# Modulated block with decay-weighted heads, long convolution and gated feed-forward network

A Trainium2 kernel in Tile, and a series of changes to it. Each change is traced through the code, then its result is given.

The kernel normalises and modulates a 512-token input, passes it through a long convolution and four gated heads, merges the two paths, and ends with a gated feed-forward network and a final norm. The large products take three matmuls over high and low halves, mostly through `mm3`; `split` and code like it make the halves on the scalar and vector engines. Weights and activations live in rings of tagged tiles, such as `big`, `s2`, `wh`/`wl` and `K`, while `x1d`, `gmd` and other DRAM tiles carry results from one phase to the next. From section 2 on, the modulation vectors in `modT` are made a block at a time by the generator `ada_later`, which `background` and `steps` advance between other work. The framework inserts the semaphores and grants ring slots; `issue_after` and `behind` only fix the issue order.

## The inputs

The reference program's inputs, by name, type and shape:

~~~text
x: float32 [1, 512, 1024]
c: float32 [1, 1024]
ctx: float32 [1, 256, 1024]
c_ctx: float32 [1024]
w_ada: float32 [1, 1024, 6144]
b_ada: float32 [1, 6144]
norm1_g: float32 [1, 1024]
w_in: float32 [1, 1024, 9232]
b_in: float32 [1, 9232]
kq_conv_w: float32 [1, 3, 2048]
kq_conv_b: float32 [1, 2048]
m_norm_g: float32 [1, 1024]
hy_conv_w: float32 [1, 3, 3072]
hy_conv_b: float32 [1, 3072]
hy_w1: float32 [1, 33, 64]
hy_b1: float32 [1, 64]
hy_w2: float32 [1, 64, 64]
hy_b2: float32 [1, 64]
hy_w3: float32 [1, 64, 64]
hy_b3: float32 [1, 64]
hy_w4: float32 [1, 64, 4096]
hy_freq: float32 [1, 64]
hy_decay: float32 [1, 2, 2, 1024]
hy_skip: float32 [1, 2, 1024]
w_pm: float32 [1, 1024, 1024]
w_ph: float32 [1, 1024, 1024]
w_out: float32 [1, 1024, 1024]
norm2_g: float32 [1, 1024]
ffn_w1: float32 [1, 1024, 2816]
ffn_w3: float32 [1, 1024, 2816]
ffn_w2: float32 [1, 2816, 1024]
final_g: float32 [1024]
~~~

## The kernel

This version passes the check below. Parts that the changes do not touch are left out, as marked.

~~~python
import math
from contextlib import contextmanager
import numpy as np
import concourse.bass as bass
import concourse.tile as tile
from concourse import mybir
F32 = mybir.dt.float32
F32R = mybir.dt.float32r
AF = mybir.ActivationFunctionType
ALU = mybir.AluOpType
PSUM = bass.MemoryType.PSUM
DRAM = bass.MemoryType.DRAM
D = 1024
SEQ = 512
CTX = 256
ROW = 64
NH = 4
DH = 256
DFF = 2816
KT = D // 128
FT = DFF // 128
EPS = 1e-6
NEG = -1e30
EMB = 33
SCRATCH = 8192
FW = 64
OFF_K, OFF_V, OFF_G, OFF_Q = 0, 1024, 2048, 2064
OFF_O = OFF_Q + D
OFF_H = OFF_O + D
OFF_GM = OFF_H + 3 * D
OFF_GH = OFF_GM + D
TWO_PI_HI = 6.28125
TWO_PI_LO = 2.0 * math.pi - 6.28125
MAGIC = 12582912.0
PI_IN = 3.1415925
VECS = [("cc", (KT, 2)), ("negt", (4,)), ("bin", (64,)), ("convw", (40, 3)), ("convb", (40,)), ("bada", (48, 2)),
# ... lines 37 to 75 left out
    def feat(x):
        t = x.shape[0]
        return x.T.reshape(KT, 128, t).transpose(1, 0, 2)
    def cols(v):
        return v.reshape(-1, 128).T
    def ftiles(w):
        k, f = w.shape
        return w.reshape(k // 128, 128, f // 128, 128).transpose(2, 1, 0, 3)
# ... lines 84 to 109 left out
    def two(w):
        r, k = w.shape
        o = np.zeros((2, r, 2, k), np.float32)
        o[0, :, 0] = o[1, :, 1] = w
        return o.reshape(2 * r, 2 * k)
# ... lines 115 to 140 left out
def build(nc, tc, I, out, dbg=None):
    from contextlib import ExitStack
    st = ExitStack()
    def pool(name, bufs=1, space=None, **kw):
        if space is not None:
            kw["space"] = space
        return tc.tile_pool(name=name, bufs=bufs, **kw)
    P0 = st.enter_context(pool("p0"))
    PW = st.enter_context(pool("pw"))
    psG = st.enter_context(pool("psg", 4, PSUM))
    psH = st.enter_context(pool("psh", 4, PSUM))
    PD = st.enter_context(pool("pd", 1, DRAM))
# ... lines 153 to 156 left out
    PR = [0]
    BUFS = {"hb": 6, "K": 2, "cx2": 2, "wr": 4, "dx": 6, "dy": 6, "st": 3, "s2": 6, "big": 16, "uh": 2, "ul": 2, "hTh": 8, "hTl": 8, "wa": 4}
    HOME = {}
    def T(p, shape, dt=F32, tag=None, bufs=None):
        uid[0] += 1
        p = HOME.get(tag, p)
        bufs = BUFS.get(tag, bufs)
        kw = {} if bufs is None else {"bufs": bufs}
        nm = f"{tag or 't'}_{uid[0]}"
        return p.tile(list(shape), dt, tag=tag or nm, name=nm, **kw)
    tails = []
    NQ, XA, AH, AQ, W0 = 4, (False, False), (2, 2), 2, (3, 0)
    def place(p, *tags):
        for tag, shape in tags:
            T(p, shape, F32, tag, 1)
    def bank(p=None):
        return T(p or psH, [128, 512], F32, "bank")
    def dump(name, ap):
        if dbg is not None and name in dbg:
            dma(dbg[name], ap)
    def load(p, key, shape, tag=None, src=None):
        t = T(p, shape, F32, tag or key)
        dma(t[:], I[key] if src is None else src)
        return t
    def split(hi, lo, x):
        act.activation(hi, x, AF.Copy)
        dve.tensor_sub(lo, x, hi.bitcast(F32))
    def store_halves(x, hi, dst):
        act.activation(hi.bitcast(F32R), x, AF.Copy)
        dve.tensor_sub(x.bitcast(F32R), x, hi)
        store(dst[0], hi)
        store(dst[1], x)
    def load_halves(hi, lo, src):
        gp.dma_start(hi, src[0].bitcast(F32R))
        gp.dma_start(lo, src[1].bitcast(F32R))
    def both(t, *at):
        return [t[(slice(None), i) + at] for i in range(2)]
    def mm3(o, wh, wl, xh, xl, first, last):
        pe.matmul(o, wh, xh, start=first, stop=False)
        pe.matmul(o, wh, xl, start=False, stop=False)
        return pe.matmul(o, wl, xh, start=False, stop=last)
    WMAX = 1088
# ... lines 199 to 203 left out
        def view(t):
            v = t[:, :n]
            return v if len(shape) == 2 else v.rearrange("p (a b) -> p a b", a=shape[1])
# ... lines 207 to 235 left out
    FT_K, FT_Q, FT_O, FT_H, FT_GM, FT_GH = 0, 8, 16, 24, 48, 56
    CV_K, CV_Q, CV_H = 0, 8, 16
# ... lines 238 to 253 left out
    raws = []
    def ada_slots(p, half):
        def rows(tag, n=2):
            return [T(p, [128, 512], F32, tag)[:] for _ in range(n)]
# ... lines 258 to 267 left out
        return slots
    def ada_load(p, half, slots):
        units = {}
        for kp in range(KT // 2):
# ... lines 272 to 279 left out
        return units
    def ada_first(p, half, units, tag):
        ps = bank()
        for k in range(KT):
# ... lines 284 to 304 left out
        def wada(j):
            w = T(PW, [128, WMAX], F32, "wr")[:, :D]
            dma(w, I["wada"][j])
            return w
# ... lines 309 to 320 left out
    def ada_row():
        th = T(PW, [128, WMAX], F32, "wr")[:, :D]
        dma(crow[:], I["crow"].broadcast_to([128, D]))
        act.activation(th, crow[:], AF.Tanh, scale=0.5)
        dve.tensor_scalar_mul(crow[:], crow[:], 0.5)
        dve.scalar_tensor_tensor(crow[:], th, 1.0, crow[:], op0=ALU.add, op1=ALU.mult)
    def rms_bcast(sums, nblk, pbank, p, tag):
        v = T(PW, [128, 8], F32, "rv", 2)
        for i, c in enumerate(sums if isinstance(sums, list) else [sums]):
            dve.tensor_scalar(v[:, i : i + c.shape[-1]], c, 1.0 / D, EPS, op0=ALU.mult, op1=ALU.add)
        r = T(PW, [128, 8], F32, "rr", 2)
        gp.tensor_tensor(r[:, :nblk], v[:, :nblk], negh[:, :nblk], op=ALU.pow)
        for b in range(nblk):
            pe.matmul(pbank[:, 128 * b : 128 * b + 128], r[:, b : b + 1].broadcast_to([128, 128]), ident, start=True, stop=True)
# ... lines 335 to 345 left out
    def filter_network(p, net):
        zT, w1, w2 = net[: 2 * EMB, :256], net[: 2 * EMB, 256:384], net[:, 384:512]
        w3, vec = net[:, 512:768].rearrange("p (a b) -> p a b", a=2), net[:, 768:772]
        F = T(p, [128, 4, SEQ], F32, "hb")
# ... lines 350 to 375 left out
    def spectrum_load(p, o, c):
        dec, skip = spectrum_vectors(p, o, c)
        act.activation(dec[:], dec[:], AF.Abs)
        return dec, skip, wsplit(I["hw4"][o, c].rearrange("p f n -> p (f n)"), [128, 512])
    def spectrum_vectors(p, o, c):
        dec = T(p, [128, 512], F32, "fd", 1)
        dma(dec[:], I["hdec"][o, c].rearrange("a f n -> a (f n)").broadcast_to([128, 512]))
        skip = T(p, [1, 256], F32, "fs", 1)
        dma(skip[:], I["hskip"][o, c])
        return dec, skip
    def filter_spectrum(p, pk, stack, negt, tabs, o, c, loaded):
# ... lines 387 to 407 left out
        def acc(o_, terms):
            for i, (t, s, r) in enumerate(terms):
                mm3(o_, th[:, t], tl[:, t], sh[:, s, r], sl[:, s, r], i == 0, i == len(terms) - 1)
        def cosr(r):
            return 2 * r
        def nsin(r):
            return 2 * r + 1
# ... lines 415 to 431 left out
        K = T(pk, [128, 2, 4, 256], F32, "K")
# ... lines 433 to 436 left out
    def long_conv(p, uh, ul, K, tabs, inv, mid, lag):
        th, tl = tabs
        ih, il = inv
        F = [None] * 4
        ee = T(p, [128, 4, 2, 256], F32, "hb")
        flat = ee[:].rearrange("p e r n -> p e (r n)")
        for a, b in ((0, 2), (1, 3)):
            F = []
# ... lines 445 to 453 left out
        X = T(p, [128, 2, 4, 256], F32, "hb")
# ... lines 455 to 466 left out
        Y = T(p, [128, 2, 4, 256], F32, "hb")
        dve.tensor_sub(Y[:, 0], t1[:, 0], t1[:, 1])
        dve.tensor_add(Y[:, 1], t2[:, 0], t2[:, 1])
        PM = T(p, [128, 2, 2, 2, 256], F32, "hb")
        dve.tensor_add(PM[:, 0], Y[:, :, 0:2], Y[:, :, 2:4])
        dve.tensor_sub(PM[:, 1], Y[:, :, 0:2], Y[:, :, 2:4])
        G = T(p, [128, 4, 2, 256], F32, "hb")
        P_, R_ = PM[:, 0, :, 0], PM[:, 0, :, 1]
        M_, S_ = PM[:, 1, :, 0], PM[:, 1, :, 1]
# ... lines 476 to 495 left out
        return ys
    def gemm(ps, wh, wl, xh, xl, n, ks=range(KT)):
        for k in ks:
            m = mm3(ps[:, :n], wh[:, k], wl[:, k], xh[k][:, :n], xl[k][:, :n], k == 0, k == KT - 1)
        tails.append(m.ins)
    def behind(lag=0):
        return tc.issue_after(tails[-1 - lag])
    def conv3_late(p, b, n, row, cv, tag):
        cb = T(p, [128, 512], F32, tag)
        act.activation(cb[:, :n], b, AF.Identity, bias=convb[:, cv : cv + 1], scale=convw[:, cv, 1:2])
        taps3(cb, b, n, row, cv)
        return cb
    def taps3(cb, pb, n, row, cv):
        c3 = cb[:, :n].rearrange("p (r t) -> p r t", t=row)
        p3 = pb[:, :n].rearrange("p (r t) -> p r t", t=row)
        w0, w2 = convw[:, cv, 0:1], convw[:, cv, 2:3]
        dve.scalar_tensor_tensor(c3[:, :, 1:], p3[:, :, :-1], w0, c3[:, :, 1:], op0=ALU.mult, op1=ALU.add)
        dve.scalar_tensor_tensor(c3[:, :, :-1], p3[:, :, 1:], w2, c3[:, :, :-1], op0=ALU.mult, op1=ALU.add)
    def conv3(p, ps, n, row, ft, cv, tag, keep=None):
        with tc.high_priority(PR[0]):
            pb = T(p, [128, 512], F32, tag)
            cb = T(p, [128, 512], F32, keep or tag)
            act.activation(cb[:, :n], ps[:, :n], AF.Identity, bias=convm["b"][:, cv : cv + 1], scale=convw[:, cv, 1:2])
            act.activation(pb[:, :n], ps[:, :n], AF.Identity, bias=bin_[:, ft : ft + 1])
            taps3(cb, pb, n, row, cv)
        return cb
    def hy_tile(p, hT, which, i, tag, keep=None):
        ft = FT_H + 8 * which + i
        wh, wl = wsplit(I["win"][ft], [128, KT, 128])
        ps = bank(psG)
        gemm(ps, wh, wl, hT[0], hT[1], SEQ)
        return conv3(p, ps, SEQ, ROW, ft, CV_H + 8 * which + i, tag, keep)
    def to_tokens(cv):
        ps = bank()
        v = cv[:].rearrange("p (m r) -> p r m", r=4)
        for r in range(4):
            pe.transpose(ps[:, 128 * r : 128 * r + 128], v[:, r], ident)
        return ps[:].rearrange("p (r n) -> p r n", r=4)
# ... lines 534 to 546 left out
    NV = 258
    def v_weights(h):
        w = 272 if h == 0 else 256
        parts = []
        for kh in range(2):
            src = [(I["wv"][h, kh], slice(0, 256))]
            if h == 0:
                src.append((I["wg"][kh], slice(256, 272)))
            parts.append(wsplit(src, [128, 4, w]))
        return parts
# ... lines 557 to 584 left out
    def silu2(p, c, n, dst):
        with tc.high_priority(PR[0]):
            th = T(p, [128, 512], F32, "s2")
            act.activation(th[:, :n], c[:, :n], AF.Tanh, scale=0.5)
            dve.scalar_tensor_tensor(th[:, :n], th[:, :n], 1.0, c[:, :n], op0=ALU.add, op1=ALU.mult)
            store(dst, th[:, :n])
# ... lines 591 to 599 left out
    def q_tile(p, i):
        wh, wl = wsplit(I["win"][FT_Q + i], [128, KT, 128])
        ps = bank(psG)
        gemm(ps, wh, wl, hT[0], hT[1], SEQ)
        c = conv3(p, ps, SEQ, ROW, FT_Q + i, CV_Q + i, "s2")
        silu2(p, c, SEQ, qd[:, i])
    def q_late(p, i):
        c = conv3_late(p, qb[i], SEQ, ROW, CV_Q + i, "s2")
        silu2(p, c, SEQ, qd[:, i])
    def gate_tile(p, ft, dst, tag="s2"):
        wh, wl = wsplit(I["win"][ft], [128, KT, 128])
        ps = bank(psG)
        gemm(ps, wh, wl, hT[0], hT[1], SEQ)
        with tc.high_priority(PR[0]):
            g = T(p, [128, SEQ], F32, tag)
            act.activation(g[:], ps[:], AF.Tanh, bias=bhalf[:, ft : ft + 1], scale=0.5)
            store(dst, g[:])
    G = {}
    def gate_math(p):
# ... lines 619 to 652 left out
        L = ps[:, 0:48].rearrange("p (b d h) -> p b d h", b=6, d=2)
# ... lines 654 to 660 left out
        LF, B = lb[:, 0], lb[:, 1]
# ... lines 662 to 707 left out
        R = S([14, 2, 4], "rt")
# ... lines 709 to 750 left out
    PIECE = (
# ... lines 752 to 754 left out
    def parts(dt=F32):
        return T(PM_, [128, 10, 128], dt, "dy"), T(PM_, [128, 8, 128], dt, "dx")
    def piece(w, d, s):
        t0, n, i, off = PIECE[d][s]
        return w[i][:, off : off + n]
    def decay(h, d):
        w = parts()
        rr = G["rr"]
        def rows(q, n, masked=False):
            ps = bank()
            s_ = sel[:, 8 * q + 4 * d + h : 8 * q + 4 * d + h + 1].broadcast_to([128, 128])
            pe.matmul(ps[:, :n], s_, rr[:, :n], start=True, stop=not masked)
            if masked:
                pe.matmul(ps[:, :n], identr[:], mask[:, d : d + 1].broadcast_to([128, 4, 128]), start=False, stop=True)
            return ps
        def put(s, b0, n, ps, c0, bias):
            act.activation(
                piece(w, d, s)[:, b0 : b0 + n], ps[:, c0 : c0 + 128 * n].rearrange("p (a b) -> p a b", a=n), AF.Exp, bias=bias
            )
# ... lines 774 to 784 left out
        return w
    def staged(src, n, hi, lo, a=None):
        t = T(PW, [128, WMAX], F32, "wr")[:, :n]
        if a:
            t = t.rearrange("p (a b) -> p a b", a=a)
        dma(t, src)
        split(hi, lo, t)
# ... lines 792 to 811 left out
    def last_of(traced):
        ends = {i.engine: i for i in traced if i.engine in (nc.vector.engine, nc.scalar.engine)}
        return list(ends.values())
    @contextmanager
    def issued_behind(ends):
        with ExitStack() as stack:
            for i in ends:
                stack.enter_context(tc.issue_after(i))
            yield
# ... lines 821 to 833 left out
    def halves(Dm):
        wh, wl = parts(F32R), parts(F32R)
        for i in (1, 0):
            split(wh[i][:], wl[i][:], Dm[i][:])
        return wh, wl
# ... lines 839 to 866 left out
    def head_gate(h):
        o = [T(PM_, [128, SEQ], F32, "s2") for _ in range(2)]
        for i in range(2):
            dma(o[i][:], od[:, 2 * h + i])
        return o
    def head_out(h, hs, o, keep=False):
        kept = []
        pt = [bank(), bank()]
        for t in range(4):
            for i in range(2):
                pe.transpose(pt[i][:, 128 * t : 128 * t + 128], hs[:, t, 128 * i : 128 * i + 128], ident)
        for i in range(2):
            hg = T(PM_, [128, 512], F32, "s2")
            act.activation(hg[:], pt[i][:], AF.Copy, scale=mngh[:, 2 * h + i : 2 * h + i + 1])
            dve.scalar_tensor_tensor(hg[:], o[i][:], 1.0, hg[:], op0=ALU.add, op1=ALU.mult)
            if keep:
                kept.append(hg)
            else:
                store_halves(hg[:], o[i][:], both(hmd, 2 * h + i))
        return kept
    P1 = ExitStack()
    PT = st.enter_context(pool("pt"))
    HOME.update({t: PT for t in ("hTh", "hTl", "K", "uh", "ul", "s2")})
    amod = T(P0, [128, KT, 2], F32, "amod")
    PH = P1.enter_context(pool("ph"))
# ... lines 892 to 897 left out
    fl = T(PH, [128, 10, 128], F32R, "dfl", 1)
    def tables(key, hi, lo, n):
        for j in range(0, n, 8):
            m = min(8, n - j)
            raw = T(PW, [128, WMAX], F32, "wr")
            v = raw[:, : 128 * m].rearrange("p (a b) -> p a b", a=m)
            dma(v, I[key][:, j : j + m])
            split(hi[:, j : j + m], lo[:, j : j + m], v)
    def spectrum(o, c, loaded=None):
        return filter_spectrum(PH, PH, stack, negt, (fh, fl), o, c, loaded or spectrum_load(PH, o, c))
    xt, cxt = [], []
    network = filter_network(PH, net)
    next(network)
    xt, cxt = [], []
    sums = bank()
    ax_, ac_ = T(PH, [128, 512], F32, "s2"), T(PH, [128, 512], F32, "s2")
    for q in range(4):
        t = T(PH, [128, 2, SEQ], F32, ("uh", "ul")[q % 2])
        dma(t[:], I["xT"][:, 2 * q : 2 * q + 2])
        for j in range(2):
# ... lines 918 to 922 left out
    raws.extend(T(PW, [128, WMAX], F32, "wr") for _ in range(NQ))
    slots = [ada_slots(PH, i) for i in range(2)]
    units = [ada_load(PH, 0, slots[0])]
    ada = ada_first(PH, 0, units[0], "s2")
    def ahead(n):
        for _ in range(n):
            m = next(ada)
        return m
    for k in range(KT):
        sq_sums(ax_, xt[k], k, 4, PH, "s2", sums)
    next(network)
    ahead(AH[0])
    xb = bank()
    rms_bcast(sums[:, :4], 4, xb, PH, "s2")
    next(network)
    ahead(AH[1])
    for k in range(4):
        dve.tensor_tensor(xt[k], xt[k], xb[:], op=ALU.mult)
    early = []
    def early_split(i):
        raw, *hl = [
            v[:, :1024].rearrange("p (a b) -> p a b", a=KT) for v in (raws[i], T(PW, [128, WMAX], F32R, "wh", 4), T(PW, [128, WMAX], F32R, "wl", 4))
        ]
        first = act.activation(hl[0], raw, AF.Copy).ins
        early.append(hl)
        yield first
        dve.tensor_sub(hl[1], raw, hl[0].bitcast(F32))
    e0 = early_split(0)
    with tc.issue_after(next(e0)):
        tr, am, copy = ahead(8 - AH[0] - AH[1])
    with tc.issue_after(am):
# ... lines 954 to 958 left out
    dma(fr, I["dftf"])
    units.append(ada_load(PH, 1, slots[1]))
    t = T(PH, [128, KT, CTX], F32, "K")
    dma(t[:], I["cxT"])
    for k in range(KT):
        cxt.append(t[:, k])
    hT = ([], [])
    def modulate(x, hi, lo, k, i, on_act):
        a_, b_ = amod[:, k, i : i + 1], modT[:, 0, k, i : i + 1]
        high = act.activation(hi, x, AF.Identity, bias=b_, scale=a_).ins
        t = x if on_act else T(PH, [128, 512], F32, "s2")[:, : x.shape[-1]]
        if on_act:
            act.activation(t, x, AF.Identity, bias=b_, scale=a_)
        else:
            dve.tensor_scalar(t, x, a_, b_, op0=ALU.mult, op1=ALU.add)
        return high, dve.tensor_sub(lo, t, hi.bitcast(F32)).ins
    def modulated(p):
        for k in range(4 * p, 4 * p + 4):
            for i, t in enumerate(("hTh", "hTl")):
                hT[i].append(T(PT, [128, SEQ], F32R, t))
            low = modulate(xt[k], hT[0][k][:], hT[1][k][:], k, 0, XA[p])
        return low
    def part(i, p):
        gemm(qps[i], *early[i], *hT, SEQ, range(4 * p, 4 * p + 4))
        if p:
            act.activation(qb[i], qps[i][:], AF.Identity, bias=bin_[:, FT_Q + i : FT_Q + i + 1])
    high, low = modulated(0)
    qps = [bank(psG) for _ in range(NQ)]
    with tc.issue_after(high), tc.issue_after(low):
        list(early_split(1))
        stack = next(network)
        act.activation(dec[:], dec[:], AF.Abs)
        w4s = T(PH, [128, 2, 512], F32R, "hb")
        split(w4s[:, 0], w4s[:, 1], w4r)
        list(early_split(2))
        for k in range(4, KT):
            dve.tensor_tensor(xt[k], xt[k], xb[:], op=ALU.mult)
        list(early_split(3))
    sp0 = spectrum(*sp.pop(0), (dec, skip, (w4s[:, 0], w4s[:, 1])))
    for i in range(AQ):
        part(i, 0)
    next(sp0)
    ada = ada_first(PH, 1, units[1], "s2")
    tr, am, copy = ahead(8)
    for i in range(AQ, NQ):
        part(i, 0)
    with tc.issue_after(high), tc.issue_after(low):
        split(fh[:], fl[:], fr)
    high, low = modulated(1)
    qb = [T(PH, [128, 512], F32, "cx2")[:] for _ in range(2)]
    g = T(PH, [128, 2, 512], F32, "gx1", 1)
    qb += [g[:, 0], g[:, 1]]
    with tc.issue_after(high), tc.issue_after(low):
        part(0, 1)
        csums, cb_ = bank(), bank()
        for k in range(KT):
            sq_sums(ac_, cxt[k], k, 2, PH, "s2", csums)
        next(sp0)
        part(1, 1)
        rms_bcast(csums[:, :2], 2, cb_, PH, "s2")
        part(2, 1)
        for k in range(KT):
# ... lines 1021 to 1030 left out
    def fetch(o, c):
        K = T(PH, [128, 2, 4, 256], F32, "K")
        dma(K[:], Kd[:, o, c])
        return K
    later = ada_later(0, 3 * KT)
    def background():
        next(later, None)
    open_spectrum = []
    def next_spectrum(between=None):
        if open_spectrum:
            with behind():
                list(open_spectrum.pop())
        if between:
            between(PH)
        if sp:
            open_spectrum.append(spectrum(*sp.pop(0)))
            next(open_spectrum[0])
            next(open_spectrum[0])
    for h in range(NH):
        v_head(PH, h, v_weights(h))
# ... lines 1051 to 1062 left out
    CF = (1, 1, 0, 1, 1, 1, 1)
# ... lines 1064 to 1067 left out
    for ft, i in ((FT_GH, 1), (FT_GM, 0)):
        for k in range(KT):
            fills.append(lambda ft=ft, i=i, k=k: gate_tile(PT, ft + k, gmd[:, i, k]))
    def fill(n):
        for _ in range(n):
            if fills:
                fills.pop(0)()
    def signal(c):
        u = (T(PH, [128, 4, 256], F32R, "uh"), T(PH, [128, 4, 256], F32R, "ul"))
        g1 = T(PH, [128, 4, 256], F32, "gx1", 1)
        def finish(which, i, cv):
            sl = slice(128 * i, 128 * i + 128)
            with behind():
                tk = to_tokens(cv)
            if which == 0:
                split(u[0][:, :, sl], u[1][:, :, sl], tk)
            else:
                act.activation(g1[:, :, sl], tk, AF.Copy)
        last = None
        for which in range(2):
            for i in range(2):
                cv = hy_tile(PH, hT, which, 2 * c + i, "s2")
                if last:
                    finish(*last)
# ... lines 1092 to 1096 left out
    for c in range(4):
        u, g1 = nxt
        x2 = []
        def mid0():
            fill(BF[c][0])
            x2.extend(hy_tile(PH, hT, 2, 2 * c + i, "s2", "cx2") for i in range(2))
        def mid1():
            ahead.append(signal(c + 1) if c < 3 else None)
            fill(BF[c][1])
        ahead = []
        ys = long_conv(PH, u[0], u[1], fetch(0, c), (fh, fl), (ih, il), mid0, LAG[0])
        z = T(PH, [128, 4, 256], F32, "hb")
        v = (T(PH, [128, 4, 256], F32R, "uh"), T(PH, [128, 4, 256], F32R, "ul"))
        for q in range(2):
            qs = slice(2 * q, 2 * q + 2)
            dve.tensor_tensor(z[:, qs], ys[q][:].rearrange("p (r n) -> p r n", r=2), g1[:, qs], op=ALU.mult)
            split(v[0][:, qs], v[1][:, qs], z[:, qs])
        ys = long_conv(PH, v[0], v[1], fetch(1, c), (fh, fl), (ih, il), mid1, LAG[1])
        y2 = T(PH, [128, 4, 256], F32, "hb")
        for q in range(2):
            act.activation(y2[:, 2 * q : 2 * q + 2], ys[q][:].rearrange("p (r n) -> p r n", r=2), AF.Copy)
        fill(BF[c][2])
        if c < 3:
            nxt, end = ahead[0]
            end()
        with behind():
            for i in range(2):
# ... lines 1124 to 1127 left out
                dve.tensor_tensor(g2, ps[:].rearrange("p (r m) -> p m r", r=4), g2, op=ALU.mult)
                store_halves(x2[i][:], T(PH, [128, SEQ], F32, "s2")[:], both(hhd, 2 * c + i))
    P1.close()
    crow = T(st.enter_context(pool("pc")), [128, D], F32, "crow")
    cf = iter(CF)
    PMS = ExitStack()
    PM_ = PMS.enter_context(pool("pm", reuse_waits="tile"))
    place(PM_, ("rrow", [128, 512]), ("mask", [128, 256]), ("identr", [128, 128]), ("sel", [128, 32]), ("selr", [128, 32]),
          ("dy", [128, 1280]), ("dx", [128, 1024]))
    def reload(src, hi, lo, ks=range(KT)):
        xs = ([], [])
        for k in ks:
            xs[0].append(hi())
            xs[1].append(lo())
            load_halves(xs[0][-1][:], xs[1][-1][:], both(src, k))
        return xs
    def scr():
        return T(PT, [128, SEQ], F32, "s2")
    def slots(tag, dt=F32R):
        return lambda: T(PT, [128, SEQ], dt, tag)
    def ph_tiles():
        hh = reload(hhd, slots("hTh"), slots("hTl"))
        for d in range(KT):
            wh, wl = wsplit(I["wph"][d], [128, KT, 128])
            g = scr()
            dma(g[:], gmd[:, 1, d])
            ps = bank(psG)
            gemm(ps, wh, wl, hh[0], hh[1], SEQ)
            dve.scalar_tensor_tensor(g[:], g[:], 1.0, ps[:], op0=ALU.add, op1=ALU.mult)
            store(y2d[:, d], g[:])
            yield
    fill(next(cf))
    L = load_head(0)
    fill(next(cf))
    V = load_values(0)
    sel = T(PM_, [128, 32], F32R, "sel")
    selr = load(PM_, "sel", [128, 32], "selr")
    act.activation(sel[:], selr[:], AF.Copy)
    mask = T(PM_, [128, 2, 128], F32R, "mask")
    maskr = load(PM_, "mask", [128, 2, 128], "s2")
    act.activation(mask[:], maskr[:], AF.Copy)
    identr = T(PM_, [128, 128], F32R, "identr")
    act.activation(identr[:], ident, AF.Copy)
    target_rows()
    def steps(n):
        for _ in range(n):
            background()
    Dm = [decay(0, d) for d in range(2)]
    fill(next(cf))
    weigh(0, L[0], L[1], Dm)
    fill(next(cf))
    W = [halves(Dm[d]) for d in range(2)]
    fill(next(cf))
    ada_row()
    steps(3)
    ph = ph_tiles()
    ST = (0, 1, 1, 0)
    PHN = ((0, 1), (1, 1), (1, 1), (0, 0))
    done = []
    def beside(h, i):
        for _ in range(PHN[h][i]):
            with issued_behind(valued if i == 0 else ()):
                next(ph)
        steps(ST[h])
    def late(keep=False):
        if done:
            with behind():
                ends.extend(head_out(*done.pop(), keep))
    ends = []
    for h in range(NH):
# ... lines 1198 to 1200 left out
        if last:
            sp_ = [T(PT, [128, 2048], F32R, "K") for _ in range(2)]
            parts_ = [[v[:, 512 * j : 512 * j + 512] for j in range(4)] for v in sp_]
            for i, tag in enumerate(("uh", "ul")):
                v = T(PT, [128, 2, SEQ], F32R, tag)
                parts_[i] += [v[:, 0], v[:, 1]]
            its = [iter(v) for v in parts_]
            hm = reload(hmd, lambda: next(its[0]), lambda: next(its[1]), range(4))
        else:
            with issued_behind(weighed):
                L = load_head(h + 1)
# ... lines 1212 to 1225 left out
        else:
            V = load_values(h + 1)
            W = [halves(Dm[d]) for d in range(2)]
            beside(h, 1)
        with tc.high_priority(PR[0] if last else 0):
            head_norm(hs)
        done.append((h, hs, head_gate(h)))
    for t in ends:
        for i in range(2):
            hm[i].append(next(its[i]))
        split(hm[0][-1], hm[1][-1], t[:])
    next(ph)
    steps(1)
    next(ph)
    steps(1)
    with behind():
        ends = head_out(*done.pop(), True)
    PMS.close()
    PF = st.enter_context(pool("pf", reuse_waits="tile"))
    BUFS["big"] = 38
    g1h = T(P0, [128, KT], F32, "g1h")
    g2h = T(P0, [128, KT], F32, "g2h")
    am2 = T(P0, [128, KT], F32, "am2")
    def big(dt=F32R):
        return T(PF, [128, SEQ], dt, "big")
    def half(t, hf):
        return t[:, 256 * hf : 256 * hf + 256]
    for t in ends:
        hi, lo = big(), big()
        split(hi[:], lo[:], t[:])
        hm[0].append(hi)
        hm[1].append(lo)
    for _ in ph:
        pass
    def staged_gemms(key, xs, n, last, finish, total, each=1):
        opened = []
        for d in range(total):
            wh, wl = wsplit(I[key][d], [128, KT, 128])
            ps = bank(psG)
            if d < n:
                gemm(ps, wh, wl, *xs, SEQ, range(last))
                opened.append((ps, wh, wl))
                if d < n - 1:
                    continue
                for j, (ps, wh, wl) in enumerate(opened):
                    with behind():
                        gemm(ps, wh, wl, *xs, SEQ, range(last, KT))
                    finish(j, ps)
            else:
                gemm(ps, wh, wl, *xs, SEQ)
                finish(d, ps)
    y = ([], [])
    def merge(d, ps):
        g = scr()
        dma(g[:], gmd[:, 0, d])
        t = scr()
        dma(t[:], y2d[:, d])
        dve.scalar_tensor_tensor(g[:], g[:], 1.0, ps[:], op0=ALU.add, op1=ALU.mult)
        dve.tensor_add(g[:], g[:], t[:])
        y[0].append(big())
        y[1].append(big())
        split(y[0][-1][:], y[1][-1][:], g[:])
        steps(1)
    staged_gemms("wpm", hm, 3, 6, merge, KT)
    dve.tensor_scalar_mul(g1h[:], modT[:, 2, :, 0], 0.5)
    def out_tile(ps, n, d, g, c0, x, xo, acc):
        sl = slice(c0, c0 + n)
        dve.scalar_tensor_tensor(xo[:, sl], ps[:, :n], g[:, d : d + 1], x[:, sl], op0=ALU.mult, op1=ALU.add)
        sq = acc if d == 0 else scr()
        act.activation(sq[:, sl], xo[:, sl], AF.Square)
        if 0 < d < KT - 1:
            dve.tensor_add(acc[:, sl], acc[:, sl], sq[:, sl])
        return sq
    def half_sums(acc, sq, hf):
        cols = []
        for b in range(2):
            sl = slice(256 * hf + 128 * b, 256 * hf + 128 * b + 128)
            s_ = bank()[:, 0:1]
            pe.matmul(s_, acc[:, sl], ones[:, 0:1], start=True, stop=False)
            pe.matmul(s_, sq[:, sl], ones[:, 0:1], start=False, stop=True)
            cols.append(s_)
        return cols
    def half_rms(cols):
        rb = bank()
        rms_bcast(cols, 2, rb, PF, "s2")
        return rb
    xq = [T(PT, [128, 4, SEQ], F32, "K") for _ in range(2)]
    x1, xr = [v[:, i] for v in xq for i in range(4)], []
    acc1 = scr()
    LAST = 4
    for d in range(KT):
        xr.append(scr() if d < KT - LAST else big(F32))
        dma(xr[-1][:], I["xT"][:, d])
    def project(d, ps):
        out_tile(ps, SEQ, d, g1h, 0, xr[d], x1[d], acc1)
        store(x1d[:, d], x1[d])
        steps(2)
    staged_gemms("wout", y, 2, KT - 1, project, KT - LAST)
    dve.scalar_tensor_tensor(am2[:], modT[:, 4, :, 0], 1.0, n2g, op0=ALU.add, op1=ALU.mult)
    ws = [wsplit(I["wout"][d], [128, KT, 128]) for d in range(KT - LAST, KT)]
    h2 = ([slots("hTh")() for _ in range(KT)], [slots("hTl")() for _ in range(KT)])
    def last_tile(hf, d):
        wh, wl = ws[d - KT + LAST]
        ps = bank(psG)
        gemm(ps, wh, wl, [half(t, hf) for t in y[0]], [half(t, hf) for t in y[1]], 256)
        return out_tile(ps, 256, d, g1h, 256 * hf, xr[d], x1[d], acc1)
    scaled = [big(F32) for _ in range(KT)]
    def norm2(hf, cols):
        with behind():
            rb = half_rms(cols)
        ts = [half(t, hf) for t in scaled]
        for k in range(KT):
            m = dve.scalar_tensor_tensor(ts[k], half(x1[k], hf), am2[:, k : k + 1], rb[:, :256], op0=ALU.mult, op1=ALU.mult)
            act.activation(half(h2[0][k], hf), ts[k], AF.Identity, bias=modT[:, 3, k, 0:1])
        with tc.issue_after(m.ins):
            for k in range(KT):
                hi = half(h2[0][k], hf).bitcast(F32)
                dve.scalar_tensor_tensor(half(h2[1][k], hf), ts[k], modT[:, 3, k, 0:1], hi, op0=ALU.add, op1=ALU.subtract)
    for d in range(KT - LAST, KT):
        sq = last_tile(0, d)
    sq1 = last_tile(1, KT - LAST)
    with behind():
        cols = half_sums(acc1, sq, 0)
    sq1 = last_tile(1, KT - LAST + 1)
    norm2(0, cols)
    for d in range(KT - LAST + 2, KT):
        sq1 = last_tile(1, d)
    store(x1d[:, KT - LAST :], xq[1][:])
    def high_first(ps, wh, wl, hf):
        n = 0
        for w, x in ((wh, 0), (wl, 0), (wh, 1)):
            for k in range(KT):
                n += 1
                m = pe.matmul(ps, w[:, k], half(h2[x][k], hf), start=n == 1, stop=n == 3 * KT)
        tails.append(m.ins)
    ff, raw = ([None] * FT, [None] * FT), []
    lead = {}
    jobs = [("w1", 0), ("w3", 0), ("w1", 1), ("w3", 1)]
    wlead = [wsplit(I[n][f], [128, KT, 128]) for n, f in jobs]
    for hf in range(2):
        for (n, f), (wh, wl) in zip(jobs, wlead):
            if hf == 0:
                if len(lead) == 1:
                    with behind():
                        cols = half_sums(acc1, sq1, 1)
                if len(lead) == 2:
                    norm2(1, cols)
                lead[n, f] = bank(psG)
            high_first(half(lead[n, f], hf), wh, wl, hf)
    later = ada_later(3 * KT, 4 * KT)
    def up(n, f):
        if (n, f) in lead:
            return lead[n, f]
        wh, wl = wsplit(I[n][f], [128, KT, 128])
        ps = bank(psG)
        gemm(ps, wh, wl, h2[0], h2[1], SEQ)
        return ps
    def silu_half(a):
        t = scr()
        act.activation(t[:], a, AF.Tanh, scale=0.5)
        dve.scalar_tensor_tensor(t[:], t[:], 1.0, a, op0=ALU.add, op1=ALU.mult)
        return t
    def gated(t, b):
        raw.append(big(F32))
        dve.tensor_tensor(raw[-1][:], t[:], b, op=ALU.mult)
    def ff_split(k, hi, lo):
        split(hi, lo, raw[k][:])
        ff[0][k], ff[1][k] = hi, lo
    KH = KT // 2
    def input_sums():
        sh = modT[:, 3, :, 0]
        dsh = T(PF, [128, KH], F32, "dsh", 1)
        dve.tensor_sub(dsh[:], sh[:, KH:], sh[:, :KH])
        for k in range(KH):
            (l0, l1), (h0, h1) = ([half(scaled[j], i) for i in range(2)] for j in (k, k + KH))
            dve.tensor_sub(l0, l1, l0)
            dve.scalar_tensor_tensor(l1, h1, dsh[:, k : k + 1], l1, op0=ALU.add, op1=ALU.subtract)
            dve.scalar_tensor_tensor(h1, h1, sh[:, k + KH : k + KH + 1], l0, op0=ALU.add, op1=ALU.subtract)
            dve.scalar_tensor_tensor(h0, h0, sh[:, k + KH : k + KH + 1], h1, op0=ALU.add, op1=ALU.subtract)
        pairs = [[T(PT, [128, 2, SEQ], F32R, t) for _ in range(2)] for t in ("uh", "ul")]
        hl = [[t[:, j] for t in p for j in range(2)] for p in pairs]
        for k in range(KT):
            if k == KH:
                for x in hl:
                    x[:0] = [big()[:] for _ in range(KH)]
            k_ = (k + KH) % KT
            hi, lo = (x[k % KH] for x in hl)
            split(hi, lo, scaled[k_][:])
        return [[[x[k + k0][:, 256 * c : 256 * c + 256] for k in range(KH)] for x in hl] for k0, c in ((0, 0), (KH, 1), (0, 1), (KH, 0))]
    def weight_sums(n, f):
        H = KH * 128
        r1, r2 = (T(PW, [128, WMAX], F32, "wr") for _ in range(2))
        dma(r1[:, : 2 * H], I[n][f].rearrange("p a b -> p (a b)"))
        dma(r2[:, : 2 * H], I[n][f + 1].rearrange("p a b -> p (a b)"))
        a11, a12, a21, a22 = r1[:, :H], r1[:, H : 2 * H], r2[:, :H], r2[:, H : 2 * H]
        def pair():
            return T(PW, [128, WMAX], F32R, "wh", 4), T(PW, [128, WMAX], F32R, "wl", 4)
        p, q, u, v = pair(), pair(), pair(), pair()
        split(p[0][:, : 2 * H], p[1][:, : 2 * H], r1[:, : 2 * H])
        split(q[0][:, :H], q[1][:, :H], a22)
        dve.tensor_tensor(a11, a11, a21, op=ALU.subtract)
        dve.tensor_tensor(a21, a21, a22, op=ALU.add)
        dve.tensor_tensor(a22, a22, a11, op=ALU.subtract)
        dve.tensor_tensor(a12, a12, a22, op=ALU.subtract)
        split(u[0][:, : 2 * H], u[1][:, : 2 * H], r1[:, : 2 * H])
        split(v[0][:, : 2 * H], v[1][:, : 2 * H], r2[:, : 2 * H])
        def blocks(w, i):
            return [[t[:, H * i + 128 * k : H * i + 128 * k + 128] for k in range(KH)] for t in w]
        return dict(a11=blocks(p, 0), a12=blocks(p, 1), a22=blocks(q, 0), s3=blocks(u, 0), s4=blocks(u, 1), s1=blocks(v, 0), s2=blocks(v, 1))
    def pair_up(n, f, ts, p):
        w = weight_sums(n, f)
        b11, b21, b22 = ([[half(t, hf) for t in x[k0 : k0 + KH]] for x in h2] for k0, hf in ((0, 0), (KH, 0), (KH, 1)))
        b = [bank(p) for _ in range(4)]
        for a, x, o in (("a11", b11, half(b[0], 0)), ("a12", b21, half(b[1], 0)), ("a22", ts[3], half(b[2], 0)), ("s3", ts[2], half(b[3], 0)),
                        ("s4", b22, half(b[3], 1)), ("s1", ts[0], half(b[2], 1)), ("s2", ts[1], half(b[1], 1))):
            for k in range(KH):
                m = mm3(o, w[a][0][k], w[a][1][k], x[0][k], x[1][k], k == 0, k == KH - 1)
        tails.append(m.ins)
        c = T(PT, [128, 2048], F32, "K")[:, :1792].rearrange("p (a n) -> p a n", a=7)
        def two(t):
            return t[:].rearrange("p (a n) -> p a n", a=2)
        def twice(i):
            return c[:, i : i + 1].broadcast_to([128, 2, 256])
        act.activation(c[:, 6], half(b[0], 0), AF.Copy)
        dve.tensor_tensor(c[:, 0:5:4], two(b[1]), twice(6), op=ALU.add)
        dve.tensor_tensor(c[:, 5:7], two(b[3]), twice(4), op=ALU.add)
        dve.tensor_tensor(c[:, 2:4], two(b[2]), twice(5), op=ALU.add)
        dve.tensor_tensor(c[:, 1], half(b[2], 1), c[:, 6], op=ALU.add)
        flat = c.rearrange("p a n -> p (a n)")
        return flat[:, :512], flat[:, 512:1024]
    LEAD, EARLY = 4, 4
    for f in range(LEAD):
        pa = up("w1", f)
        pb = up("w3", f)
        gated(silu_half(pa[:]), pb[:])
        if f == 1:
            ts = input_sums()
    early = 0
    for f in range(LEAD, FT, 2):
        t = [silu_half(a) for a in pair_up("w1", f, ts, psH)]
        if f // 2 % 2 in (0,):
            b = pair_up("w3", f, ts, psG)
        else:
            b = [up("w3", f + i)[:] for i in range(2)]
        for i in range(2):
            gated(t[i], b[i])
        if early < EARLY and f > LEAD:
            ff_split(early, big()[:], big()[:])
            early += 1
    def places():
        for _ in range(KT):
            yield slots("hTh")()[:], slots("hTl")()[:]
        for _ in range(FT - EARLY - KT - 4):
            yield big()[:], big()[:]
        for _ in range(2):
            u, v = (T(PT, [128, 2, SEQ], F32R, t) for t in ("uh", "ul"))
            for j in range(2):
                yield u[:, j], v[:, j]
    free = places()
    x1.clear()
    xq = [T(PT, [128, 4, SEQ], F32, "K") for _ in range(2)]
    acc2 = scr()
    def last_norm(hf, sq):
        rb = half_rms(half_sums(acc2, sq, hf))
        r2 = rb[:, :256].rearrange("p (a n) -> p a n", a=1).broadcast_to([128, 2, 256])
        for d in range(0, KT, 2):
            t = scr()[:].rearrange("p (a n) -> p a n", a=2)
            dve.tensor_tensor(t, xq[d // 4][:, d % 4 : d % 4 + 2, 256 * hf : 256 * hf + 256], r2, op=ALU.mult)
            dma(half2(out, d, hf), t)
    def half2(o, d, hf):
        return o[:, d : d + 2, 256 * hf : 256 * hf + 256]
    def w2_part(d, k0):
        n = min(8, FT - k0)
        wh, wl = wsplit(I["w2"][d, :, k0 : k0 + n], [128, n, 128])
        return [(wh[:, k], wl[:, k]) for k in range(n)]
    def reload_x1(i):
        store(xq[i][:], x1d[:, 4 * i : 4 * i + 4])
        x1.extend(xq[i][:, j] for j in range(4))
    pair = [bank() for _ in range(2)]
    for k0 in (0, 8, 16):
        ws = [w2_part(d, k0) for d in range(2)]
        for k in range(k0, min(k0 + 8, FT)):
            if ff[0][k] is None:
                ff_split(k, *next(free))
            for d in range(2):
                m = mm3(pair[d][:], *ws[d][k - k0], ff[0][k][:], ff[1][k][:], k == 0, k == FT - 1)
        if k0 < 16:
            reload_x1(k0 // 8)
    tails.append(m.ins)
    def down_tile(d, ps, c0, n):
        sl = slice(c0, c0 + n)
        sq = out_tile(ps, n, d, g2h, c0, x1[d], x1[d], acc2)
        act.activation(x1[d][:, sl], x1[d][:, sl], AF.Copy, scale=fing[:, d : d + 1])
        return sq
    for d in range(2, KT):
        ws = []
        for k0 in (0, 8, 16):
            ws += w2_part(d, k0)
            if d == 2:
                steps(3)
        for c0, n in ((0, SEQ),) if d < KT - 1 else ((0, 256), (256, 256)):
            ps = bank(psG)
            sl = slice(c0, c0 + n)
            for k in range(FT):
                mm3(ps[:, :n], ws[k][0], ws[k][1], ff[0][k][:, sl], ff[1][k][:, sl], k == 0, k == FT - 1)
            if d == 2:
                dve.tensor_scalar_mul(g2h[:], modT[:, 5, :, 0], 0.5)
                for j in range(2):
                    down_tile(j, pair[j], 0, SEQ)
            sq = down_tile(d, ps, c0, n)
            if n < SEQ:
                last_norm(c0 // 256, sq)
    st.close()
def kernel(**inputs):
    import concourse.bacc as bacc
    from concourse.bass_utils import run_bass_kernel_spmd
    nc = bacc.Bacc("TRN2", target_bir_lowering=False, num_devices=1, dynamic_dma_scratch_size=SCRATCH)
    arrays = lay_out(inputs)
    aps = {k: nc.dram_tensor(f"in_{k}", v.shape, F32, kind="ExternalInput").ap() for k, v in arrays.items()}
    o = nc.dram_tensor("out_y", (128, KT, SEQ), F32, kind="ExternalOutput").ap()
    with tile.TileContext(nc) as tc:
# ... lines 1547 to 1551 left out
~~~

## The check

Each version is built for the chip and then run in the instruction-level simulator with its race detector on. The run must end, and the outputs must be finite and agree with the reference within bounds. A version can fail by a data race (a PSUM bank conflict among them), a semaphore race, a deadlock, NaN or inf, wrong values, a read of memory that it has not written, or a refusal by the build. The simulator fills memory that was never written with NaN and refuses most reads of bytes that still belong to an earlier tile. Tile gives a tile its slot at its first write; tiles of one tag take their slots in the order in which the code first writes them, while other ready work may be reordered; a deadlock over slots is found when the kernel is built.

## Change 1, to the kernel above

~~~diff
--- before.py
+++ after.py
@@ -1179,9 +1179,9 @@
     W = [halves(Dm[d]) for d in range(2)]
     fill(next(cf))
     ada_row()
-    steps(3)
+    steps(2)
     ph = ph_tiles()
-    ST = (0, 1, 1, 0)
+    ST = (0, 0, 0, 0)
     PHN = ((0, 1), (1, 1), (1, 1), (0, 0))
     done = []
     def beside(h, i):
~~~

The change takes one of the three background steps from before the head loop and all those of `beside`, leaving `ada_later` to be advanced fewer times. Two things are to be checked: whether `modT[:, 2]` is fully written where `g1h` reads it, and whether the steps still run before `am2` and `norm2` write every column of `modT[:, 3]` and `modT[:, 4]` that they read.

`later = ada_later(0, 3 * KT)` covers 24 blocks, eight for each of sections 2, 3 and 4 of `modT`; the later range `3 * KT, 4 * KT` serves section 5. `wada(j)` fetches one block's weights and `background` takes one step. Before `g1h` stand `steps(2)`, two `steps(1)` around `next(ph)`, and eight `merge` calls with `steps(1)`; every entry of `ST` is 0. That makes 2 + 2 + 8 = 12 steps, so the eight blocks of `modT[:, 2]` are there.

`staged_gemms("wout", y, 2, KT - 1, project, KT - LAST)` then calls `project` four times with `steps(2)`, which brings the total to 20. Section 3 ends with block 15, but the first step only fetches weights, so blocks 19 to 23, five of the eight in section 4, have not been made.

The next line forms `am2` from `modT[:, 4, :, 0]`, all eight columns in one instruction, so it reads columns never written. They are not made later either, because `later = ada_later(3 * KT, 4 * KT)` replaces the generator. A chip would scale by leftover bytes.

Verdict: it reads memory that it has not written, or goes out of bounds.

Result: the version read memory that it had not written, or went out of bounds.

~~~text
RuntimeError: Attempt to read data for sbuf tensor modT_6_78 (id: 11) accessed memory that's partially uninitialized
~~~

## Change 2, to the kernel above

~~~diff
--- before.py
+++ after.py
@@ -1179,9 +1179,9 @@
     W = [halves(Dm[d]) for d in range(2)]
     fill(next(cf))
     ada_row()
-    steps(3)
+    steps(2)
     ph = ph_tiles()
-    ST = (0, 1, 1, 0)
+    ST = (0, 0, 0, 0)
     PHN = ((0, 1), (1, 1), (1, 1), (0, 0))
     done = []
     def beside(h, i):
@@ -1235,14 +1235,12 @@
             hm[i].append(next(its[i]))
         split(hm[0][-1], hm[1][-1], t[:])
     next(ph)
-    steps(1)
     next(ph)
-    steps(1)
     with behind():
         ends = head_out(*done.pop(), True)
     PMS.close()
     PF = st.enter_context(pool("pf", reuse_waits="tile"))
-    BUFS["big"] = 38
+    BUFS["big"] = 34
     g1h = T(P0, [128, KT], F32, "g1h")
     g2h = T(P0, [128, KT], F32, "g2h")
     am2 = T(P0, [128, KT], F32, "am2")
@@ -1285,7 +1283,7 @@
         y[0].append(big())
         y[1].append(big())
         split(y[0][-1][:], y[1][-1][:], g[:])
-        steps(1)
+        steps(2)
     staged_gemms("wpm", hm, 3, 6, merge, KT)
     dve.tensor_scalar_mul(g1h[:], modT[:, 2, :, 0], 0.5)
     def out_tile(ps, n, d, g, c0, x, xo, acc):
@@ -1391,7 +1389,7 @@
     def ff_split(k, hi, lo):
         split(hi, lo, raw[k][:])
         ff[0][k], ff[1][k] = hi, lo
-    KH = KT // 2
+    KH, ring = KT // 2, [0]
     def input_sums():
         sh = modT[:, 3, :, 0]
         dsh = T(PF, [128, KH], F32, "dsh", 1)
@@ -1419,14 +1417,17 @@
         dma(r2[:, : 2 * H], I[n][f + 1].rearrange("p a b -> p (a b)"))
         a11, a12, a21, a22 = r1[:, :H], r1[:, H : 2 * H], r2[:, :H], r2[:, H : 2 * H]
         def pair():
+            ring[0] += 1
+            if ring[0] % 5 == 0:
+                return T(PF, [128, 2 * H], F32R, "xh", 1), T(PF, [128, 2 * H], F32R, "xl", 1)
             return T(PW, [128, WMAX], F32R, "wh", 4), T(PW, [128, WMAX], F32R, "wl", 4)
         p, q, u, v = pair(), pair(), pair(), pair()
         split(p[0][:, : 2 * H], p[1][:, : 2 * H], r1[:, : 2 * H])
         split(q[0][:, :H], q[1][:, :H], a22)
-        dve.tensor_tensor(a11, a11, a21, op=ALU.subtract)
-        dve.tensor_tensor(a21, a21, a22, op=ALU.add)
-        dve.tensor_tensor(a22, a22, a11, op=ALU.subtract)
-        dve.tensor_tensor(a12, a12, a22, op=ALU.subtract)
+        gp.tensor_tensor(a11, a11, a21, op=ALU.subtract)
+        gp.tensor_tensor(a21, a21, a22, op=ALU.add)
+        gp.tensor_tensor(a22, a22, a11, op=ALU.subtract)
+        gp.tensor_tensor(a12, a12, a22, op=ALU.subtract)
         split(u[0][:, : 2 * H], u[1][:, : 2 * H], r1[:, : 2 * H])
         split(v[0][:, : 2 * H], v[1][:, : 2 * H], r2[:, : 2 * H])
         def blocks(w, i):
@@ -1460,18 +1461,18 @@
         gated(silu_half(pa[:]), pb[:])
         if f == 1:
             ts = input_sums()
+    background()
     early = 0
     for f in range(LEAD, FT, 2):
         t = [silu_half(a) for a in pair_up("w1", f, ts, psH)]
-        if f // 2 % 2 in (0,):
-            b = pair_up("w3", f, ts, psG)
-        else:
-            b = [up("w3", f + i)[:] for i in range(2)]
+        b = pair_up("w3", f, ts, psG)
         for i in range(2):
             gated(t[i], b[i])
         if early < EARLY and f > LEAD:
-            ff_split(early, big()[:], big()[:])
-            early += 1
+            for _ in range(1):
+                ff_split(early, big()[:], big()[:])
+                early += 1
+        background()
     def places():
         for _ in range(KT):
             yield slots("hTh")()[:], slots("hTl")()[:]
@@ -1484,6 +1485,7 @@
     free = places()
     x1.clear()
     xq = [T(PT, [128, 4, SEQ], F32, "K") for _ in range(2)]
+    dve.tensor_scalar_mul(g2h[:], modT[:, 5, :, 0], 0.5)
     acc2 = scr()
     def last_norm(hf, sq):
         rb = half_rms(half_sums(acc2, sq, hf))
@@ -1517,21 +1519,15 @@
         sq = out_tile(ps, n, d, g2h, c0, x1[d], x1[d], acc2)
         act.activation(x1[d][:, sl], x1[d][:, sl], AF.Copy, scale=fing[:, d : d + 1])
         return sq
+    for d in range(2):
+        down_tile(d, pair[d], 0, SEQ)
     for d in range(2, KT):
-        ws = []
-        for k0 in (0, 8, 16):
-            ws += w2_part(d, k0)
-            if d == 2:
-                steps(3)
+        ws = [w for k0 in (0, 8, 16) for w in w2_part(d, k0)]
         for c0, n in ((0, SEQ),) if d < KT - 1 else ((0, 256), (256, 256)):
             ps = bank(psG)
             sl = slice(c0, c0 + n)
             for k in range(FT):
                 mm3(ps[:, :n], ws[k][0], ws[k][1], ff[0][k][:, sl], ff[1][k][:, sl], k == 0, k == FT - 1)
-            if d == 2:
-                dve.tensor_scalar_mul(g2h[:], modT[:, 5, :, 0], 0.5)
-                for j in range(2):
-                    down_tile(j, pair[j], 0, SEQ)
             sq = down_tile(d, ps, c0, n)
             if n < SEQ:
                 last_norm(c0 // 256, sq)
~~~

The change moves background steps of the first `ada_later` later and those of the second earlier, cuts `big` to 34 slots, pairs every `w3` product in the loop from `LEAD` on, adds `xh`/`xl` weight tiles, moves weight sums to `gp` and computes `g2h` before the down projection. Two things are to be checked: whether the `big` tiles live at once fit 34 slots, and whether the `ada_later` steps complete each part of `modT` before `g1h`, `am2`, `norm2` and `g2h` read it.

Before the feed-forward come 4 `big` tiles for `ends`, 16 for `y`, 4 for `xr` and 8 for `scaled`: 32. `raw[0]` and `raw[1]` make 34. The 8 tiles of `input_sums` reuse slots of `ends`, `y` and `xr`, whose readers are earlier matmuls and `out_tile`. In the paired loop those 8 stay, the `raw` tiles grow to 22, and four early splits each trade one `raw` for two halves: 8 + 18 + 8 = 34. Once the sums are read 26 remain, and every split from `places` frees a `raw`. The tags `xh` and `xl` are separate; two owners of their single slot are five `pair()` calls apart, so the matmuls of an earlier `pair_up` free it. 34 × 2048 + 2 × 4096 bytes equals the former 38 × 2048. The operands now on `gp` are `wr` tiles in SBUF.

The first `ada_later` has 24 blocks. `steps(2)` and eight `merge` calls with `steps(2)` give 18 steps before `g1h`, which needs the first 8. Four `project` calls add 8, so `am2` and `norm2` follow 26 steps. The second range has 8 blocks; one `background()` before the loop and one in each of its nine turns give 10 before `g2h` reads section 5.

Verdict: it passes the check.

Result: the version passed the check.

## Change 3, on top of change 2

~~~diff
--- before.py
+++ after.py
@@ -1454,7 +1454,7 @@
         dve.tensor_tensor(c[:, 1], half(b[2], 1), c[:, 6], op=ALU.add)
         flat = c.rearrange("p a n -> p (a n)")
         return flat[:, :512], flat[:, 512:1024]
-    LEAD, EARLY = 4, 4
+    LEAD, EARLY = 4, 2
     for f in range(LEAD):
         pa = up("w1", f)
         pb = up("w3", f)
~~~

The change lowers `EARLY` from 4 to 2, so two fewer feed-forward tiles are split inside the paired loop and two more take places from `places`. Two things are to be checked: whether `places` yields one pair for every `ff` entry still `None`, and whether the unsplit `raw` tiles, the early halves, the tiles of `input_sums` and the later pairs fit the 34 `big` slots.

`FT` is 22, so with `EARLY` = 2 the loop over `w2` finds `ff[0][k]` equal to `None` for `k` = 2 to 21, which is 20 entries. `places` yields 8 pairs of `hTh`/`hTl`, then `FT - EARLY - KT - 4` = 8 pairs of `big`, then 2 × 2 from `uh` and `ul`. The sum is 20, so `next(free)` has a pair for each.

In the paired loop 8 `big` tiles of `input_sums` stay live. The two splits, at `f` = 6 and 8, each release one `raw` and add two halves, so at the end the ring holds 8 + 20 + 4 = 32 of 34. The last reader of the sums is `pair_up("w3", 20, ts, psG)`, which waits on none of the later tiles; after it 24 are held.

The `hTh`/`hTl` slots held `h2`, last read by the same products. Splitting into them frees `raw[2]` to `raw[9]` and leaves 16. The 8 `big` pairs then add 16 tiles, 32 even before another `raw` is freed. Each request finds a slot.

Verdict: it passes the check.

Result: the version passed the check.

## Change 4, on top of change 3

~~~diff
--- before.py
+++ after.py
@@ -1316,7 +1316,6 @@
         dma(xr[-1][:], I["xT"][:, d])
     def project(d, ps):
         out_tile(ps, SEQ, d, g1h, 0, xr[d], x1[d], acc1)
-        store(x1d[:, d], x1[d])
         steps(2)
     staged_gemms("wout", y, 2, KT - 1, project, KT - LAST)
     dve.scalar_tensor_tensor(am2[:], modT[:, 4, :, 0], 1.0, n2g, op0=ALU.add, op1=ALU.mult)
@@ -1474,9 +1473,11 @@
                 early += 1
         background()
     def places():
+        for _ in range(4):
+            yield big()[:], big()[:]
         for _ in range(KT):
             yield slots("hTh")()[:], slots("hTl")()[:]
-        for _ in range(FT - EARLY - KT - 4):
+        for _ in range(FT - EARLY - KT - 8):
             yield big()[:], big()[:]
         for _ in range(2):
             u, v = (T(PT, [128, 2, SEQ], F32R, t) for t in ("uh", "ul"))
~~~

The change drops the per-tile store of `x1` to `x1d` in `project` and makes `places` yield four `big` pairs before the `hTh`/`hTl` ones. Two things are to be checked: whether the 34 `big` slots can supply those four pairs while the `raw` tiles are still held, and whether every part of `x1d` that `reload_x1` reads has been written.

When the paired loop ends, 20 `raw` tiles and 4 early halves are live in `big`. The 8 tiles of `input_sums` were last read by the final `pair_up`, which waits on nothing from `places`. That is 24 of 34 slots, and four pairs bring 32 before any `raw` is freed. `places` yields 4 + 8 + (22 - 2 - 8 - 8) + 4 = 20 pairs for the 20 entries still `None`. This place holds.

`x1` is a view of two `K` tiles. `project` is called for `d` = 0 to 3, since its `staged_gemms` has `KT - LAST` = 4 tiles, and the removed line stored `x1d[:, 0]` to `x1d[:, 3]`. The store that remains, `store(x1d[:, KT - LAST :], xq[1][:])`, starts at index 4.

The on-chip copies do not survive: `pair_up` takes its `c` tiles from the two-slot `K` ring, and `x1.clear()` drops the views. `reload_x1(0)` then loads `x1d[:, 0:4]` into the new `xq[0]`. All of those DRAM bytes are unwritten, so NaN enters. A chip would add stale DRAM contents to the residual.

Verdict: it produces NaN or inf.

Result: the version produced NaN or inf.

~~~text
NonfiniteError: x1d_16_88 has 262144 nan elements, 100%
~~~

## Change 5, on top of change 3

~~~diff
--- before.py
+++ after.py
@@ -1474,9 +1474,11 @@
                 early += 1
         background()
     def places():
+        for _ in range(4):
+            yield big()[:], big()[:]
         for _ in range(KT):
             yield slots("hTh")()[:], slots("hTl")()[:]
-        for _ in range(FT - EARLY - KT - 4):
+        for _ in range(FT - EARLY - KT - 8):
             yield big()[:], big()[:]
         for _ in range(2):
             u, v = (T(PT, [128, 2, SEQ], F32R, t) for t in ("uh", "ul"))
~~~

The change makes `places` yield four of its `big` pairs before the `hTh`/`hTl` pairs and takes those four from the later `big` group. Two things are to be checked: whether the first four pairs can get `big` slots from tiles whose release does not depend on them, and whether `places` still yields exactly one pair for every `ff` entry that is `None`.

At the end of the paired loop `big` holds 20 unsplit `raw` tiles, 4 early halves, and the 8 tiles of `input_sums`: 32 of 34. The last reader of those 8 is `pair_up("w3", 20, ts, psG)`. Its products need weights, `ts` and `h2`, all written before, and nothing that `places` yields. They finish and leave 24 held.

The first four pairs, for `k` = 2 to 5, ask for 8 slots: 24 + 8 = 32, inside 34 even if no `raw` were released. Each `split` also frees its `raw[k]`, so 28 remain after them. The eight `hTh`/`hTl` pairs for `k` = 6 to 13 free eight more `raw` tiles, and 20 remain. The second `big` group adds at most 8, giving 28.

The generator yields 4 pairs from `big`, `KT` = 8 from `hTh`/`hTl`, `FT - EARLY - KT - 8` = 22 - 2 - 8 - 8 = 4 from `big`, and 2 × 2 from `uh`/`ul`. The total of 20 matches the entries 2 to 21 that are `None`.

Verdict: it passes the check.

Result: the version passed the check.

## Change 6, on top of change 3

~~~diff
--- before.py
+++ after.py
@@ -1438,7 +1438,7 @@
         b11, b21, b22 = ([[half(t, hf) for t in x[k0 : k0 + KH]] for x in h2] for k0, hf in ((0, 0), (KH, 0), (KH, 1)))
         b = [bank(p) for _ in range(4)]
         for a, x, o in (("a11", b11, half(b[0], 0)), ("a12", b21, half(b[1], 0)), ("a22", ts[3], half(b[2], 0)), ("s3", ts[2], half(b[3], 0)),
-                        ("s4", b22, half(b[3], 1)), ("s1", ts[0], half(b[2], 1)), ("s2", ts[1], half(b[1], 1))):
+                        ("s1", ts[0], half(b[2], 1)), ("s2", ts[1], half(b[1], 1)), ("s4", b22, half(b[3], 1))):
             for k in range(KH):
                 m = mm3(o, w[a][0][k], w[a][1][k], x[0][k], x[1][k], k == 0, k == KH - 1)
         tails.append(m.ins)
~~~

The change moves the `s4` product in `pair_up` from fifth to last, after `s1` and `s2`. Two things are to be checked: whether each product's `start=True` falls when no other accumulation group is open in its bank of `b`, and whether the weight tiles of `u`, now read until the end, free their `wh`/`wl` or `xh`/`xl` slots without waiting on later work.

Each product runs `KH` = 4 calls of `mm3`, twelve consecutive matmuls, with `start` on the first and `stop` on the last. `b[1]` takes `a12` then `s2`, `b[2]` takes `a22` then `s1`, `b[3]` takes `s3` then `s4`. The framework keeps the matmuls into one bank of one tile in queue order and TensorE completes matmuls in program order, so the group in the first half of a bank is complete when the other half starts. As the PSUM page of the Trainium skill states, the first matmul of a group clears the bank's written bits and not its data; the finished half keeps its sum and gets no further addition. The reads into `c` are traced after the loop, and each waits for the products that it reads.

`u` supplies `s3` and `s4`, so it is now released last, and `v` one product earlier. All four pairs of `weight_sums` are written before the products, which need only them, `ts`, `h2` and four banks. They run to the end without any tile of the next call, so `wh` and `wl` are freed. Two owners of the single `xh`/`xl` slot are five `pair()` calls apart, hence in different calls of four.

Verdict: it passes the check.

Result: the version passed the check.
